# A change to a kernel

A Trainium2 kernel in Tile. Each change is traced through the code before it is run; then its result is given, and at the end why.

## The inputs

From the reference program:

~~~python
D_MODEL = 1024
BATCH = 1
SEQ = 2048
DEPTH = 1
D_MIX = D_MODEL
D_A = D_MIX // 2
D_B = D_MIX - D_A
CHUNK = 128
H_A = 4
HD_A = D_A // H_A
H_B = 4
HD_B = D_B // H_B
CONV_W = 31
D_FF = 4 * D_MODEL
IN_COLS = 2 * D_A + 2 * D_B
EPS = 1e-6
kernel_name = "hybrid_sgu_conformer_conv_block"
_drawn_inputs = setup_inputs
def setup_inputs(seed: int = 0) -> dict:
    key = jax.random.key(seed)
    ks = jax.random.split(key, 20)
    f32 = jnp.float32
    nrm = lambda k, shape, scale: jax.random.normal(k, shape, f32) * scale
    return {
        "x": jax.random.normal(ks[0], (BATCH, SEQ, D_MODEL), f32),
        "norm1_g": 1.0 + nrm(ks[1], (DEPTH, D_MODEL), 0.05),
        "w_in": nrm(ks[2], (DEPTH, D_MODEL, IN_COLS), D_MODEL ** -0.5),
        "sgu_ln_g": 1.0 + nrm(ks[3], (DEPTH, D_A), 0.05),
        "sgu_ln_b": nrm(ks[4], (DEPTH, D_A), 0.02),
        "sgu_w": nrm(ks[5], (DEPTH, H_A, CHUNK, CHUNK), CHUNK ** -0.5),
        "sgu_b": 1.0 + nrm(ks[6], (DEPTH, H_A, CHUNK), 0.1),
        "conv_w": nrm(ks[7], (DEPTH, CONV_W, D_B), CONV_W ** -0.5),
        "conv_b": nrm(ks[8], (DEPTH, D_B), 0.02),
        "conv_ln_g": 1.0 + nrm(ks[9], (DEPTH, D_B), 0.05),
        "conv_ln_b": nrm(ks[10], (DEPTH, D_B), 0.02),
        "w_out": nrm(ks[11], (DEPTH, D_MIX, D_MODEL), D_MIX ** -0.5),
        "norm2_g": 1.0 + nrm(ks[12], (DEPTH, D_MODEL), 0.05),
        "w_ff1": nrm(ks[13], (DEPTH, D_MODEL, D_FF), D_MODEL ** -0.5),
        "w_ff2": nrm(ks[14], (DEPTH, D_FF, D_MODEL), D_FF ** -0.5),
        "final_g": 1.0 + nrm(ks[15], (D_MODEL,), 0.05),
    }
def setup_inputs(seed=0):
    import zlib
    import numpy as np
    out = dict(_drawn_inputs(seed))
    spreads = {}
    factors = {'sgu_ln_g': 4.247,
     'sgu_ln_b': 24.792,
     'conv_b': 4.045,
     'conv_ln_b': 7.055,
     'conv_ln_g': 3.636,
     'sgu_b': 2.922}
    for name, (base, spread) in spreads.items():
        noise = np.random.default_rng([zlib.crc32(name.encode()), seed]).standard_normal(out[name].shape)
        drawn = base * np.exp(spread * noise) if base else spread * noise
        out[name] = __import__('jax').numpy.asarray(drawn.astype(out[name].dtype))
    for name, factor in factors.items():
        out[name] = (out[name] * factor).astype(out[name].dtype)
    return out
~~~

## The kernel

This version passes the check below.

~~~python
from contextlib import ExitStack
import concourse.bass as bass
import concourse.tile as tile
from concourse import mybir
from concourse.masks import make_identity
from concourse._compat import with_exitstack
F32 = mybir.dt.float32
F32R = mybir.dt.float32r
BF16 = mybir.dt.bfloat16
AF = mybir.ActivationFunctionType
ALU = mybir.AluOpType
P = 128
D = 1024
S = 2048
NB = 4
TB = 512
KD = D // P
NF = 32
TAPS = 31
HALO = TAPS - 1
EPS = 1e-6
V_G1, V_G2, V_LNG, V_LNB, V_CB, V_CG, V_CBE = 0, 8, 16, 20, 24, 28, 32
V_FG = 36
V_CW = 44
NV = V_CW + 4 * TAPS
CH = 2
W_SLOTS = 10
R_SLOTS = 2
A_SLOTS = 20
G_SLOTS = 17
T_SLOTS = 8
AHEAD = 3
LAG = 1.5
NUP = 3
TK = 3
SLACK = 2.0
class Clocked:
    def __init__(self, engine, cost):
        self.engine, self.cost, self.time = engine, cost, 0.0
    def __getattr__(self, name):
        op = getattr(self.engine, name)
        def call(out, *args, **kwargs):
            n = 1
            for d in out.shape[1:]:
                n *= d
            self.time += self.cost(n)
            return op(out, *args, **kwargs)
        return call
@with_exitstack
def hybrid_block_kernel(
    ctx: ExitStack,
    tc: tile.TileContext,
    x: bass.AP,
    xt: bass.AP,
    w_ct: bass.AP,
    w_v: bass.AP,
    w_o: bass.AP,
    w_1: bass.AP,
    w_2: bass.AP,
    sgu_wt: bass.AP,
    sgu_b: bass.AP,
    vecs: bass.AP,
    out: bass.AP,
):
    nc = tc.nc
    dve = Clocked(nc.vector, lambda n: 0.12 + n / 960.0)
    pe = Clocked(nc.tensor, lambda n: n / 2400.0)
    const = ctx.enter_context(tc.tile_pool(name="const", bufs=1))
    wpool = ctx.enter_context(tc.tile_pool(name="wpool", bufs=W_SLOTS))
    rpool = ctx.enter_context(tc.tile_pool(name="rpool", bufs=R_SLOTS))
    act = ctx.enter_context(tc.tile_pool(name="act", bufs=A_SLOTS))
    resid = ctx.enter_context(tc.tile_pool(name="resid", bufs=8))
    gpool = ctx.enter_context(tc.tile_pool(name="gpool", bufs=G_SLOTS))
    t2 = ctx.enter_context(tc.tile_pool(name="t2", bufs=T_SLOTS))
    small = ctx.enter_context(tc.tile_pool(name="small", bufs=4))
    ps_mm = ctx.enter_context(tc.tile_pool(name="ps_mm", bufs=4, space=bass.MemoryType.PSUM))
    ps_cv = ctx.enter_context(tc.tile_pool(name="ps_cv", bufs=2, space=bass.MemoryType.PSUM))
    ps_tp = ctx.enter_context(tc.tile_pool(name="ps_tp", bufs=2, space=bass.MemoryType.PSUM))
    def tmp(name, dtype=F32):
        return t2.tile([P, 512], dtype, tag="tmp", name=name)
    def held(name):
        return gpool.tile([P, HALO + TB], F32, tag="g", name=name)[:, :TB]
    def mm_tile(name):
        return ps_mm.tile([P, 512], F32, tag="mm", name=name)
    def tp_tile(name):
        return ps_tp.tile([P, 512], F32, tag="tp", name=name)
    def tiny(name, n=4):
        return small.tile([P, n], F32, tag=f"{name}{n}", name=name)
    def act_pair(name):
        return (act.tile([P, 1024], F32R, tag="act", name=f"{name}_hi"),
                act.tile([P, 1024], F32R, tag="act", name=f"{name}_lo"))
    def split(src, hi, lo):
        nc.scalar.copy(hi, src)
        nc.gpsimd.tensor_tensor(lo, src, hi.bitcast(F32), op=ALU.subtract)
    def halves(pair):
        return [(pair[0][:, a * 512:a * 512 + 512], pair[1][:, a * 512:a * 512 + 512])
                for a in range(2)]
    def mm3(ps, lhs, rhs, start, stop):
        (lh, ll), (rh, rl) = lhs, rhs
        pe.matmul(ps, lh, rh, start=start, stop=False)
        pe.matmul(ps, lh, rl, start=False, stop=False)
        pe.matmul(ps, ll, rh, start=False, stop=stop)
    def blk(hl, k):
        sl = slice(k * P, k * P + P)
        return hl[0][:, sl], hl[1][:, sl]
    def col_ap(c):
        return w_ct[c].rearrange("p k c -> p (k c)")
    stage_weights = {
        "g": [col_ap(c) for j in range(4) for c in (12 + j, 8 + j)],
        "v": [w_v[kp].rearrange("p a c -> p (a c)") for kp in range(4)]
        + [col_ap(j) for j in range(4)],
        "o": [w_o[d].rearrange("p k c -> p (k c)") for d in range(KD)],
        "f": [ap for c in range(NF // CH) for ap in
              [w_1[c * CH + f].rearrange("p k c -> p (k c)") for f in range(CH)]
              + [w_2[c * CH + f] for f in range(CH)]],
    }
    stream = [ap for stage in "vgvgvgovgofoof" for ap in stage_weights[stage]]
    raws, loaded = [], []
    taken = [0]
    def load_w(n):
        while len(raws) < min(n, len(stream)):
            raw = rpool.tile([P, 1024], F32, tag="raw", name="raw")
            nc.sync.dma_start(raw, stream[len(raws)])
            raws.append(raw)
    def prefetch(n):
        while len(loaded) < min(n, len(stream)):
            load_w(len(loaded) + 1)
            hi = wpool.tile([P, 1024], F32R, tag="w", name="w_hi")
            lo = wpool.tile([P, 1024], F32R, tag="w", name="w_lo")
            split(raws[len(loaded)], hi, lo)
            loaded.append((hi, lo))
            load_w(len(loaded) + R_SLOTS - 1)
    def next_w():
        prefetch(taken[0] + 1 + AHEAD)
        taken[0] += 1
        return loaded[taken[0] - 1]
    vec = const.tile([P, NV], F32, name="vec")
    nc.sync.dma_start(vec, vecs)
    ident = const.tile([P, P], F32, name="ident")
    make_identity(nc, ident)
    ones = const.tile([P, P], F32, name="ones")
    nc.vector.memset(ones, 1.0)
    nhalf = const.tile([P, 1], F32, name="nhalf")
    nc.vector.memset(nhalf, -0.5)
    wt = const.tile([P, 4, P], F32, name="wt")
    cbias = const.tile([P, 4, P], F32, name="cbias")
    def v(off, j):
        return vec[:, off + j:off + j + 1]
    def rsqrt(dst, src, mul):
        n = dst.shape[1]
        ve = tiny("ve")
        dve.tensor_scalar(ve[:, :n], src, mul, EPS, op0=ALU.mult, op1=ALU.add)
        nc.gpsimd.tensor_tensor(dst, ve[:, :n], nhalf.to_broadcast([P, n]), op=ALU.pow)
    waiting, chains, tails = [], [], []
    def conv_chain(j, g, dst):
        acc = ps_cv.tile([P, 512], F32, tag="cv", name="acc")
        c = None
        for k in range(TAPS):
            cw = V_CW + j * TAPS + k
            w = vec[:, cw:cw + 1]
            if k == 0:
                dve.tensor_scalar(acc, g[:, 0:TB], w, v(V_CB, j), op0=ALU.mult, op1=ALU.add)
            else:
                if k == TAPS - 1:
                    c = tmp("c")
                dve.scalar_tensor_tensor(
                    acc if c is None else c, g[:, k:k + TB], w, acc, op0=ALU.mult, op1=ALU.add)
            yield
        tails.append([dve.time + LAG, conv_tail(j, c, dst)])
    def conv_tail(j, c, dst):
        pt = tp_tile("ct")
        st = small.tile([P, 4, 6], F32, tag="st", name="st")
        mv = small.tile([P, 4, 2], F32, tag="mv", name="mv")
        rs = tiny("rs")
        for i in range(4):
            pe.transpose(pt[:, i * P:(i + 1) * P], c[:, i * P:(i + 1) * P], ident)
        for i in range(4):
            dve.bn_stats(st[:, i, :], pt[:, i * P:(i + 1) * P])
        for i in range(4):
            dve.bn_aggr(mv[:, i, :], st[:, i, :])
        rsqrt(rs, mv[:, :, 1], 1.0)
        yield dve.time + 2 * LAG
        for i in range(4):
            dve.tensor_scalar(
                c[:, i * P:(i + 1) * P], pt[:, i * P:(i + 1) * P], mv[:, i, 0:1],
                rs[:, i:i + 1], op0=ALU.subtract, op1=ALU.mult)
        yield dve.time + LAG
        pb = tp_tile("cb")
        for i in range(4):
            pe.transpose(pb[:, i * P:(i + 1) * P], c[:, i * P:(i + 1) * P], ident)
        y = held("y")
        nc.scalar.activation(y, pb, AF.Silu, scale=v(V_CG, j), bias=v(V_CBE, j))
        dst[4 + j] = y
        yield None
    def background():
        for t in list(tails):
            if pe.time >= t[0]:
                t[0] = next(t[1])
                if t[0] is None:
                    tails.remove(t)
        while dve.time < pe.time - SLACK:
            while len(chains) < 2 and waiting:
                chains.append(waiting.pop(0))
            if not chains:
                dve.time = max(dve.time, pe.time - SLACK)
                return
            ch = chains.pop(0)
            if next(ch, 0) != 0:
                chains.append(ch)
    h = [[] for _ in range(NB)]
    h2 = [[] for _ in range(NB)]
    parts = [[None] * KD for _ in range(NB)]
    mix = [[] for _ in range(NB)]
    xr = [[] for _ in range(NB)]
    acc = [[] for _ in range(NB)]
    queue = []
    def tick(n=2):
        while n and queue:
            if next(queue[0], 0) == 0:
                queue.pop(0)
            else:
                n -= 1
        background()
    def drain():
        while queue:
            if next(queue[0], 0) == 0:
                queue.pop(0)
    def norm1(b, r):
        ss = tiny("ss")
        xin = []
        def load(i):
            xin.append(act.tile([P, 1024], F32, tag="act", name="xin"))
            nc.sync.dma_start(xin[i], x[(4 * b + i) * P:(4 * b + i + 1) * P, :])
        load(0)
        for i in range(4):
            if i < 3:
                load(i + 1)
            yield
            junk = t2.tile([P, 1024], BF16, tag="tmp", name="junk")
            nc.scalar.activation(junk, xin[i], AF.Square, accum_out=ss[:, i:i + 1])
        rsqrt(r, ss, 1.0 / D)
    def spread(r, ps):
        dg = tmp("dg")
        n = r.shape[1]
        for i in range(n):
            dve.tensor_scalar_mul(dg[:, i * P:(i + 1) * P], ident, r[:, i:i + 1])
        yield
        pe.matmul(ps, ones, dg[:, :n * P], start=True, stop=True)
    def make_h(b, h):
        r = tiny("r1")
        yield from norm1(b, r)
        yield
        ps = tp_tile("rbc")
        yield from spread(r, ps)
        hf = []
        def load(k):
            hf.append(tmp("hf"))
            nc.sync.dma_start(hf[k], xt[b, k // 2, :, k % 2, :])
        load(0)
        for k in range(KD):
            if k < KD - 1:
                load(k + 1)
            yield
            if k % 2 == 0:
                pair = halves(act_pair("h"))
            dve.scalar_tensor_tensor(
                hf[k], hf[k], v(V_G1, k), ps, op0=ALU.mult, op1=ALU.mult)
            split(hf[k], *pair[k % 2])
            h.append(pair[k % 2])
    def split_mix(src, mix):
        pair = None
        for k in range(KD):
            if k % 2 == 0:
                pair = halves(act_pair("m"))
            split(src[k], *pair[k % 2])
            mix.append(pair[k % 2])
            yield
    def load_resid(b, kp):
        t = resid.tile([P, 1024], F32, tag="xr", name="xr")
        tc.keep_in_program_order(
            nc.sync.dma_start(t, xt[b, kp].rearrange("p a t -> p (a t)")))
        xr[b] += [t[:, 0:512], t[:, 512:1024]]
    def load_resids(b):
        for kp in range(4):
            load_resid(b, kp)
            yield
    def square_add(acc, src):
        sq = tmp("sq")[:, :src.shape[1]]
        nc.scalar.activation(sq, src, AF.Square)
        if not acc:
            acc.append(sq)
        else:
            nc.gpsimd.tensor_tensor(acc[0], acc[0], sq, op=ALU.add)
    def rms(acc, ps):
        yield
        n = ps.shape[1] // P
        pc = tp_tile("ssum")
        for i in range(n):
            pe.matmul(pc[:, i:i + 1], acc[0][:, i * P:(i + 1) * P], ones[:, 0:1],
                      start=True, stop=True)
        r = tiny("r1")[:, :n]
        rsqrt(r, pc[:, :n], 1.0 / D)
        yield
        yield from spread(r, ps)
    def make_h2(b):
        ps = tp_tile("rbc2")
        yield from rms(acc[b], ps)
        for k in range(KD):
            yield
            if k % 2 == 0:
                pair = halves(act_pair("h2"))
            hf = tmp("hf")
            tc.keep_in_program_order(dve.scalar_tensor_tensor(
                hf, xr[b][k], v(V_G2, k), ps, op0=ALU.mult, op1=ALU.mult))
            split(hf, *pair[k % 2])
            h2[b].append(pair[k % 2])
    def finish(b, acc, cols):
        n = cols.stop - cols.start
        ps = tp_tile("rbc3")[:, :n]
        yield from rms(acc, ps)
        for kp in range(4):
            o = act.tile([P, 2, n], F32, tag="act", name="o")
            for a in range(2):
                yield
                tc.keep_in_program_order(dve.scalar_tensor_tensor(
                    o[:, a, :], xr[b][2 * kp + a][:, cols], v(V_FG, 2 * kp + a), ps,
                    op0=ALU.mult, op1=ALU.mult))
            if b < 2:
                load_resid(b + 2, kp)
            nc.sync.dma_start(out[b, kp, :, :, cols], o)
    def columns(h, name):
        w = next_w()
        ps = mm_tile(name)
        for k in range(KD):
            mm3(ps, blk(w, k), h[k], k == 0, k == KD - 1)
        return ps
    halo = [None] * 4
    def stage_g(b, h, dst, late, r_rows=None):
        for j in range(4):
            pg = columns(h, "pg")
            sg = tmp("sg")
            if r_rows is None:
                nc.scalar.activation(sg, pg, AF.Sigmoid)
            else:
                dve.tensor_tensor(sg, pg, r_rows, op=ALU.mult)
                nc.scalar.activation(sg, sg, AF.Sigmoid)
                nc.gpsimd.tensor_tensor(sg, sg, r_rows, op=ALU.mult)
            if late:
                late.pop()()
            tick()
            pv = columns(h, "pv")
            g = gpool.tile([P, HALO + TB], F32, tag="g", name="g")
            if b == 0:
                nc.gpsimd.memset(g[:, :HALO], 0.0)
            else:
                nc.gpsimd.tensor_copy(g[:, :HALO], halo[j])
            dve.tensor_tensor(g[:, HALO:], pv, sg, op=ALU.mult)
            if b < NB - 1:
                halo[j] = small.tile([P, HALO], F32, tag="halo", name="halo", bufs=5)
                nc.gpsimd.tensor_copy(halo[j], g[:, TB:])
            waiting.append(conv_chain(j, g, dst))
            tick()
    def stage_v(b, h, dst, r=None):
        ps = [mm_tile("pvv") for _ in range(4)]
        for kp in range(4):
            w = halves(next_w())
            for i in range(4):
                for a in range(2):
                    k = 2 * kp + a
                    mm3(ps[i], blk(h[k], i), w[a], k == 0, k == KD - 1)
            tick()
        mv = small.tile([P, 4, 2], F32, tag="mv", name="vmv")
        rs = tiny("rs")
        gv = []
        for i in range(4):
            gv.append(tmp("gv"))
            nc.scalar.activation(
                gv[i], ps[i], AF.Gelu, scale=1.0 if r is None else r[:, i:i + 1])
            st = small.tile([P, 6], F32, tag="vst", name="vst")
            dve.bn_stats(st, gv[i])
            dve.bn_aggr(mv[:, i, :], st)
        rsqrt(rs, mv[:, :, 1], 1.0)
        r_rows = None
        if r is not None:
            pr = tp_tile("rbc")
            for _ in spread(r, pr):
                pass
            r_rows = held("r_rows")
            dve.tensor_copy(r_rows, pr)
        def gate(j, u):
            pm = tp_tile("sgu")
            for i in range(4):
                pe.matmul(
                    pm[:, i * P:(i + 1) * P], gv[i][:, j * P:(j + 1) * P], wt[:, j, :],
                    start=True, stop=True)
            pm3 = pm.rearrange("p (c t) -> p c t", t=P)
            dve.scalar_tensor_tensor(
                pm3, pm3, v(V_LNG, j), cbias[:, j:j + 1, :].to_broadcast([P, 4, P]),
                op0=ALU.mult, op1=ALU.add)
            dve.tensor_tensor(u, pm, u, op=ALU.mult)
            dst[j] = u
        late = []
        for j in range(4):
            pu = columns(h, "pu")
            u = held("u")
            if r_rows is not None:
                dve.tensor_tensor(u, pu, r_rows, op=ALU.mult)
            nc.scalar.activation(u, pu if r_rows is None else u, AF.Gelu)
            if j == 0:
                for i in range(4):
                    dve.tensor_scalar(
                        gv[i], gv[i], mv[:, i, 0:1], rs[:, i:i + 1],
                        op0=ALU.subtract, op1=ALU.mult)
            else:
                gate(*late.pop())
            late.append((j, u))
            tick()
        return [lambda: gate(*late.pop())], r_rows
    def stage_o(mix, xr, acc, n=2):
        for d in range(KD):
            ps = columns(mix, "po")
            dve.tensor_tensor(xr[d], ps, xr[d], op=ALU.add)
            square_add(acc, xr[d])
            tick(n)
    def stage_f(half, before_last):
        nchunk = NF // CH
        accs = [[], []]
        hts, xrs = h2[2 * half:2 * half + 2], xr[2 * half:2 * half + 2]
        def f_tiles():
            return [hl for _ in range(CH // 2) for hl in halves(act_pair("f"))]
        def up(w, t, fk, n=2):
            ps = mm_tile("pf")
            for k in range(KD):
                mm3(ps, blk(w, k), hts[t][k], k == 0, k == KD - 1)
            r = tmp("r")
            nc.scalar.activation(r, ps, AF.Relu)
            dve.scalar_tensor_tensor(r, ps, 0.0, r, op0=ALU.max, op1=ALU.mult)
            split(r, *fk)
            tick(n)
        def down(w2, t, fk, ticks=(3, 7), n=2, acc=None, cols=slice(0, TB), soon=False):
            lead = 4 if soon else 1
            for ds in [range(lead)] + [range(d, d + 1) for d in range(lead, KD)]:
                pss = [mm_tile("py")[:, :cols.stop - cols.start] for _ in ds]
                for f in range(CH):
                    fc = fk[f][0][:, cols], fk[f][1][:, cols]
                    for d, ps in zip(ds, pss):
                        mm3(ps, blk(w2[f], d), fc, f == 0, f == CH - 1)
                for d, ps in zip(ds, pss):
                    xs = xrs[t][d][:, cols]
                    dve.tensor_tensor(xs, ps, xs, op=ALU.add)
                    if acc is not None:
                        square_add(acc, xs)
                    if d in ticks:
                        tick(n)
        every = tuple(range(KD))
        for c in range(nchunk):
            first, last = c == 0, c == nchunk - 1
            w1 = [next_w() for _ in range(CH)]
            fk = [f_tiles(), f_tiles()]
            for f in range(CH):
                up(w1[f], 0, fk[0][f], 4 if first else 2)
            if first:
                w2 = [next_w() for _ in range(CH)]
                down(w2, 0, fk[0], n=4)
                drain()
            for f in range(CH):
                if last and half and f == CH - 1:
                    break
                up(w1[f], 1, fk[1][f])
            if first:
                down(w2, 1, fk[1])
                continue
            w2 = [next_w() for _ in range(CH)]
            if not last:
                for t in range(2):
                    down(w2, t, fk[t])
                continue
            before_last()
            acc = []
            down(w2, 0, fk[0], (1, 3, 5, 7), 3, acc)
            queue.append(finish(2 * half, acc, slice(0, TB)))
            if not half:
                acc = []
                down(w2, 1, fk[1], (1, 3, 5, 7), 6, acc)
                queue.append(finish(2 * half + 1, acc, slice(0, TB)))
                continue
            up(w1[CH - 1], 1, fk[1][CH - 1], NUP)
            for i in range(2):
                cols = slice(i * TB // 2, (i + 1) * TB // 2)
                acc = []
                down(w2, 1, fk[1], every[TK:] if i == 0 else every, 1, acc, cols, i == 0)
                queue.append(finish(2 * half + 1, acc, cols))
            drain()
    xk = []
    for kp in range(4):
        load_w(min(kp + 1, R_SLOTS))
        xk.append(act.tile([P, 1024], F32, tag="act", name="xk"))
        nc.sync.dma_start(xk[kp], xt[0, kp].rearrange("p a t -> p (a t)"))
    r0 = tiny("r1")
    stats = norm1(0, r0)
    next(stats)
    nc.sync.dma_start(wt, sgu_wt.rearrange("h s t -> s h t"))
    nc.sync.dma_start(cbias, sgu_b.unsqueeze(0).to_broadcast([P, 4, P]))
    nc.gpsimd.affine_select(
        out=wt, in_=wt, pattern=[[0, 4], [1, P]], compare_op=ALU.is_ge, fill=0.0,
        base=0, channel_multiplier=-1)
    for kp in range(4):
        prefetch(kp + 1)
        for a, hl in enumerate(halves(act_pair("h"))):
            xa = xk[kp][:, a * 512:a * 512 + 512]
            g1 = v(V_G1, 2 * kp + a)
            nc.scalar.activation(hl[0], xa, AF.Copy, scale=g1)
            dve.scalar_tensor_tensor(
                hl[1], xa, g1, hl[0].bitcast(F32), op0=ALU.mult, op1=ALU.subtract)
            h[0].append(hl)
    queue.append(stats)
    def make_cbias():
        for j in range(4):
            ps = tp_tile("rowsum")
            pe.matmul(ps[:, :P], ones, wt[:, j, :], start=True, stop=True)
            dve.scalar_tensor_tensor(
                cbias[:, j, :], ps[:, :P], v(V_LNB, j), cbias[:, j, :], op0=ALU.mult, op1=ALU.add)
            yield
    queue.append(make_cbias())
    late, r_rows = stage_v(0, h[0], parts[0], r0)
    queue.append(make_h(1, h[1]))
    stage_g(0, h[0], parts[0], late, r_rows)
    drain()
    late, _ = stage_v(1, h[1], parts[1])
    queue.append(make_h(2, h[2]))
    stage_g(1, h[1], parts[1], late)
    drain()
    late, _ = stage_v(2, h[2], parts[2])
    queue.append(split_mix(parts[0], mix[0]))
    queue.append(load_resids(0))
    stage_g(2, h[2], parts[2], late)
    drain()
    queue.append(make_h(3, h[3]))
    stage_o(mix[0], xr[0], acc[0])
    drain()
    queue.append(make_h2(0))
    late, _ = stage_v(3, h[3], parts[3])
    queue.append(split_mix(parts[1], mix[1]))
    queue.append(load_resids(1))
    stage_g(3, h[3], parts[3], late)
    drain()
    stage_o(mix[1], xr[1], acc[1])
    queue.append(make_h2(1))
    def to_second_half():
        queue.append(split_mix(parts[2], mix[2]))
    stage_f(0, to_second_half)
    queue.append(split_mix(parts[3], mix[3]))
    stage_o(mix[2], xr[2], acc[2], 3)
    drain()
    queue.append(make_h2(2))
    stage_o(mix[3], xr[3], acc[3])
    drain()
    queue.append(make_h2(3))
    stage_f(1, lambda: None)
    drain()
_INS = ["x", "xt", "w_ct", "w_v", "w_o", "w_1", "w_2", "sgu_wt", "sgu_b", "vecs"]
def kernel(x, norm1_g, w_in, sgu_ln_g, sgu_ln_b, sgu_w, sgu_b, conv_w, conv_b,
           conv_ln_g, conv_ln_b, w_out, norm2_g, w_ff1, w_ff2, final_g):
    import numpy as np
    import concourse.bacc as bacc
    from concourse.bass_utils import run_bass_kernel_spmd
    def c(a):
        return np.ascontiguousarray(a)
    xs = np.asarray(x)[0]
    wi, wo = np.asarray(w_in)[0], np.asarray(w_out)[0]
    w1, w2 = np.asarray(w_ff1)[0], np.asarray(w_ff2)[0]
    def cols(a):
        return np.asarray(a)[0].reshape(-1, P).T
    cw = np.asarray(conv_w)[0].reshape(TAPS, 4, P).transpose(2, 1, 0).reshape(P, 4 * TAPS)
    arrays = {
        "x": c(xs),
        "xt": c(xs.reshape(NB, TB, 4, 2, P).transpose(0, 2, 4, 3, 1)),
        "w_ct": c(wi.reshape(KD, P, 16, P).transpose(2, 1, 0, 3)),
        "w_v": c(wi[:, 512:1024].reshape(4, 2, P, 512).transpose(0, 2, 1, 3)),
        "w_o": c(wo.reshape(KD, P, KD, P).transpose(2, 1, 0, 3)),
        "w_1": c(w1.reshape(KD, P, NF, P).transpose(2, 1, 0, 3)),
        "w_2": c(w2.reshape(NF, P, D)),
        "sgu_wt": c(np.asarray(sgu_w)[0].transpose(0, 2, 1)),
        "sgu_b": c(np.asarray(sgu_b)[0]),
        "vecs": c(np.concatenate(
            [cols(a) for a in (norm1_g, norm2_g, sgu_ln_g, sgu_ln_b, conv_b, conv_ln_g, conv_ln_b)]
            + [np.asarray(final_g).reshape(-1, P).T, cw], axis=1)),
    }
    nc = bacc.Bacc("TRN2", target_bir_lowering=False, num_devices=1,
                   dynamic_dma_scratch_size=1024)
    args, ins = [], {}
    for name in _INS:
        a = arrays[name]
        ins[f"in_{name}"] = a
        args.append(nc.dram_tensor(f"in_{name}", a.shape, mybir.dt.from_np(a.dtype), kind="ExternalInput").ap())
    o = nc.dram_tensor("out_0", (NB, 4, P, 2, TB), F32, kind="ExternalOutput").ap()
    with tile.TileContext(nc, schedule_with_timeline_sim=True) as tc:
        hybrid_block_kernel(tc, *args, o)
    r = run_bass_kernel_spmd(nc, [ins], core_ids=[0])
    y = r.results[0]["out_0"].transpose(0, 4, 1, 3, 2)
    return c(y).reshape(1, S, D)
~~~

## The check

Each version is built for the chip and then run in the instruction-level simulator with its race detector on. The run must end, and the outputs must be finite and agree with the reference within bounds. A version can fail by a data race, a semaphore race, a deadlock, NaN or inf, wrong values, a read of memory that it has not written, or a refusal by the build. The simulator fills memory that was never written with NaN and refuses most reads of bytes that still belong to an earlier tile. Tile gives a tile its slot at its first write; tiles of one tag take their slots in the order in which the code first writes them, while other ready work may be reordered; a deadlock over slots is found when the kernel is built. The race detector takes semaphore waits and drains, with what follows from them, as order. Queue order serves between TensorE's matmuls and transposes, except in the row-tile case below; on another engine it does not order a compute instruction's write after an earlier compute instruction's read, whatever the distance. It also counts as data races, when nothing orders them, two engines on one PSUM bank and 32-partition quadrant, reads included; two matmuls from different row tiles of one tiling mode into one bank and quadrant; and two Pool instructions in which different Q7 cores both read or both write the same 16 partitions, the cores being counted from each operand's start partition. A wait on an engine's compute instruction covers its earlier compute instructions. Most reads of SBUF or PSUM bytes last written under another tensor's name are refused, padding included.

## Change 1, to the kernel above

~~~diff
--- before.py
+++ after.py
@@ -1,4 +1,5 @@
 from contextlib import ExitStack
+from itertools import chain
 import concourse.bass as bass
 import concourse.tile as tile
 from concourse import mybir
@@ -66,16 +67,25 @@
     dve = Clocked(nc.vector, lambda n: 0.12 + n / 960.0)
     pe = Clocked(nc.tensor, lambda n: n / 2400.0)
     const = ctx.enter_context(tc.tile_pool(name="const", bufs=1))
-    wpool = ctx.enter_context(tc.tile_pool(name="wpool", bufs=W_SLOTS))
-    rpool = ctx.enter_context(tc.tile_pool(name="rpool", bufs=R_SLOTS))
-    act = ctx.enter_context(tc.tile_pool(name="act", bufs=A_SLOTS))
-    resid = ctx.enter_context(tc.tile_pool(name="resid", bufs=8))
-    gpool = ctx.enter_context(tc.tile_pool(name="gpool", bufs=G_SLOTS))
-    t2 = ctx.enter_context(tc.tile_pool(name="t2", bufs=T_SLOTS))
     small = ctx.enter_context(tc.tile_pool(name="small", bufs=4))
-    ps_mm = ctx.enter_context(tc.tile_pool(name="ps_mm", bufs=4, space=bass.MemoryType.PSUM))
-    ps_cv = ctx.enter_context(tc.tile_pool(name="ps_cv", bufs=2, space=bass.MemoryType.PSUM))
-    ps_tp = ctx.enter_context(tc.tile_pool(name="ps_tp", bufs=2, space=bass.MemoryType.PSUM))
+    dram = ctx.enter_context(tc.tile_pool(name="dram", bufs=1, space=bass.MemoryType.DRAM))
+    mixer = ctx.enter_context(ExitStack())
+    def pool(stack, name, bufs, psum=False):
+        return stack.enter_context(tc.tile_pool(
+            name=name, bufs=bufs, reuse_waits="tile",
+            space=bass.MemoryType.PSUM if psum else bass.MemoryType.SB))
+    wpool = pool(mixer, "wpool", W_SLOTS)
+    rpool = pool(mixer, "rpool", R_SLOTS)
+    act = pool(mixer, "act", A_SLOTS)
+    resid = pool(mixer, "resid", 8)
+    gpool = pool(mixer, "gpool", G_SLOTS)
+    t2 = pool(mixer, "t2", T_SLOTS)
+    ps_mm = pool(mixer, "ps_mm", 4, True)
+    ps_cv = pool(mixer, "ps_cv", 2, True)
+    ps_tp = pool(mixer, "ps_tp", 2, True)
+    x1_d = dram.tile([NB, 4, P, 1024], F32, name="x1_d")
+    f_d = [dram.tile([8, 4, P, 2, TB], F32, name=f"f_d{i}") for i in range(2)]
+    w2_d = dram.tile([8, 7, P, 2, 2, 512], F32, name="w2_d")
     def tmp(name, dtype=F32):
         return t2.tile([P, 512], dtype, tag="tmp", name=name)
     def held(name):
@@ -110,11 +120,8 @@
         "v": [w_v[kp].rearrange("p a c -> p (a c)") for kp in range(4)]
         + [col_ap(j) for j in range(4)],
         "o": [w_o[d].rearrange("p k c -> p (k c)") for d in range(KD)],
-        "f": [ap for c in range(NF // CH) for ap in
-              [w_1[c * CH + f].rearrange("p k c -> p (k c)") for f in range(CH)]
-              + [w_2[c * CH + f] for f in range(CH)]],
     }
-    stream = [ap for stage in "vgvgvgovgofoof" for ap in stage_weights[stage]]
+    stream = [ap for stage in "vgvgvgovgooo" for ap in stage_weights[stage]]
     raws, loaded = [], []
     taken = [0]
     def load_w(n):
@@ -213,6 +220,8 @@
     mix = [[] for _ in range(NB)]
     xr = [[] for _ in range(NB)]
     acc = [[] for _ in range(NB)]
+    xt1 = [[] for _ in range(NB)]
+    r2 = [const.tile([P, 4], F32, name=f"r2_{b}") for b in range(NB)]
     queue = []
     def tick(n=2):
         while n and queue:
@@ -279,6 +288,7 @@
         t = resid.tile([P, 1024], F32, tag="xr", name="xr")
         tc.keep_in_program_order(
             nc.sync.dma_start(t, xt[b, kp].rearrange("p a t -> p (a t)")))
+        xt1[b].append(t)
         xr[b] += [t[:, 0:512], t[:, 512:1024]]
     def load_resids(b):
         for kp in range(4):
@@ -291,43 +301,14 @@
             acc.append(sq)
         else:
             nc.gpsimd.tensor_tensor(acc[0], acc[0], sq, op=ALU.add)
-    def rms(acc, ps):
+    def token_rms(acc, r):
         yield
-        n = ps.shape[1] // P
+        n = r.shape[1]
         pc = tp_tile("ssum")
         for i in range(n):
             pe.matmul(pc[:, i:i + 1], acc[0][:, i * P:(i + 1) * P], ones[:, 0:1],
                       start=True, stop=True)
-        r = tiny("r1")[:, :n]
         rsqrt(r, pc[:, :n], 1.0 / D)
-        yield
-        yield from spread(r, ps)
-    def make_h2(b):
-        ps = tp_tile("rbc2")
-        yield from rms(acc[b], ps)
-        for k in range(KD):
-            yield
-            if k % 2 == 0:
-                pair = halves(act_pair("h2"))
-            hf = tmp("hf")
-            tc.keep_in_program_order(dve.scalar_tensor_tensor(
-                hf, xr[b][k], v(V_G2, k), ps, op0=ALU.mult, op1=ALU.mult))
-            split(hf, *pair[k % 2])
-            h2[b].append(pair[k % 2])
-    def finish(b, acc, cols):
-        n = cols.stop - cols.start
-        ps = tp_tile("rbc3")[:, :n]
-        yield from rms(acc, ps)
-        for kp in range(4):
-            o = act.tile([P, 2, n], F32, tag="act", name="o")
-            for a in range(2):
-                yield
-                tc.keep_in_program_order(dve.scalar_tensor_tensor(
-                    o[:, a, :], xr[b][2 * kp + a][:, cols], v(V_FG, 2 * kp + a), ps,
-                    op0=ALU.mult, op1=ALU.mult))
-            if b < 2:
-                load_resid(b + 2, kp)
-            nc.sync.dma_start(out[b, kp, :, :, cols], o)
     def columns(h, name):
         w = next_w()
         ps = mm_tile(name)
@@ -416,81 +397,16 @@
             late.append((j, u))
             tick()
         return [lambda: gate(*late.pop())], r_rows
-    def stage_o(mix, xr, acc, n=2):
+    def stage_o(b, n=2):
+        mix_b, xr_b, acc_b = mix[b], xr[b], acc[b]
         for d in range(KD):
-            ps = columns(mix, "po")
-            dve.tensor_tensor(xr[d], ps, xr[d], op=ALU.add)
-            square_add(acc, xr[d])
+            ps = columns(mix_b, "po")
+            dve.tensor_tensor(xr_b[d], ps, xr_b[d], op=ALU.add)
+            square_add(acc_b, xr_b[d])
+            if d % 2:
+                nc.sync.dma_start(x1_d[b, d // 2], xt1[b][d // 2])
             tick(n)
-    def stage_f(half, before_last):
-        nchunk = NF // CH
-        accs = [[], []]
-        hts, xrs = h2[2 * half:2 * half + 2], xr[2 * half:2 * half + 2]
-        def f_tiles():
-            return [hl for _ in range(CH // 2) for hl in halves(act_pair("f"))]
-        def up(w, t, fk, n=2):
-            ps = mm_tile("pf")
-            for k in range(KD):
-                mm3(ps, blk(w, k), hts[t][k], k == 0, k == KD - 1)
-            r = tmp("r")
-            nc.scalar.activation(r, ps, AF.Relu)
-            dve.scalar_tensor_tensor(r, ps, 0.0, r, op0=ALU.max, op1=ALU.mult)
-            split(r, *fk)
-            tick(n)
-        def down(w2, t, fk, ticks=(3, 7), n=2, acc=None, cols=slice(0, TB), soon=False):
-            lead = 4 if soon else 1
-            for ds in [range(lead)] + [range(d, d + 1) for d in range(lead, KD)]:
-                pss = [mm_tile("py")[:, :cols.stop - cols.start] for _ in ds]
-                for f in range(CH):
-                    fc = fk[f][0][:, cols], fk[f][1][:, cols]
-                    for d, ps in zip(ds, pss):
-                        mm3(ps, blk(w2[f], d), fc, f == 0, f == CH - 1)
-                for d, ps in zip(ds, pss):
-                    xs = xrs[t][d][:, cols]
-                    dve.tensor_tensor(xs, ps, xs, op=ALU.add)
-                    if acc is not None:
-                        square_add(acc, xs)
-                    if d in ticks:
-                        tick(n)
-        every = tuple(range(KD))
-        for c in range(nchunk):
-            first, last = c == 0, c == nchunk - 1
-            w1 = [next_w() for _ in range(CH)]
-            fk = [f_tiles(), f_tiles()]
-            for f in range(CH):
-                up(w1[f], 0, fk[0][f], 4 if first else 2)
-            if first:
-                w2 = [next_w() for _ in range(CH)]
-                down(w2, 0, fk[0], n=4)
-                drain()
-            for f in range(CH):
-                if last and half and f == CH - 1:
-                    break
-                up(w1[f], 1, fk[1][f])
-            if first:
-                down(w2, 1, fk[1])
-                continue
-            w2 = [next_w() for _ in range(CH)]
-            if not last:
-                for t in range(2):
-                    down(w2, t, fk[t])
-                continue
-            before_last()
-            acc = []
-            down(w2, 0, fk[0], (1, 3, 5, 7), 3, acc)
-            queue.append(finish(2 * half, acc, slice(0, TB)))
-            if not half:
-                acc = []
-                down(w2, 1, fk[1], (1, 3, 5, 7), 6, acc)
-                queue.append(finish(2 * half + 1, acc, slice(0, TB)))
-                continue
-            up(w1[CH - 1], 1, fk[1][CH - 1], NUP)
-            for i in range(2):
-                cols = slice(i * TB // 2, (i + 1) * TB // 2)
-                acc = []
-                down(w2, 1, fk[1], every[TK:] if i == 0 else every, 1, acc, cols, i == 0)
-                queue.append(finish(2 * half + 1, acc, cols))
-            drain()
+        queue.append(token_rms(acc_b, r2[b]))
     xk = []
     for kp in range(4):
         load_w(min(kp + 1, R_SLOTS))
@@ -536,27 +452,297 @@
     stage_g(2, h[2], parts[2], late)
     drain()
     queue.append(make_h(3, h[3]))
-    stage_o(mix[0], xr[0], acc[0])
+    stage_o(0)
     drain()
-    queue.append(make_h2(0))
     late, _ = stage_v(3, h[3], parts[3])
     queue.append(split_mix(parts[1], mix[1]))
     queue.append(load_resids(1))
     stage_g(3, h[3], parts[3], late)
     drain()
-    stage_o(mix[1], xr[1], acc[1])
-    queue.append(make_h2(1))
-    def to_second_half():
-        queue.append(split_mix(parts[2], mix[2]))
-    stage_f(0, to_second_half)
-    queue.append(split_mix(parts[3], mix[3]))
-    stage_o(mix[2], xr[2], acc[2], 3)
+    stage_o(1)
+    while waiting or chains or tails:
+        pe.time += 1.0
+        background()
+    for b in (2, 3):
+        queue.append(split_mix(parts[b], mix[b]))
+        queue.append(load_resids(b))
+        drain()
+        stage_o(b)
     drain()
-    queue.append(make_h2(2))
-    stage_o(mix[3], xr[3], acc[3])
-    drain()
-    queue.append(make_h2(3))
-    stage_f(1, lambda: None)
+    mixer.close()
+    def fmm(ps, lhs, rhs, start, stop):
+        (lh, ll), (rh, rl) = lhs, rhs
+        for n, (a, b) in enumerate(((lh, rh), (lh, rl), (ll, rh))):
+            nc.tensor.matmul(ps, a, b, start=start and n == 0, stop=stop and n == 2,
+                             skip_group_check=True)
+    def combos_a(r11, r12, r21, r22, new):
+        s1 = new()
+        nc.vector.tensor_tensor(s1, r21, r22, op=ALU.add)
+        s3 = new()
+        nc.vector.tensor_tensor(s3, r11, r21, op=ALU.subtract)
+        yield 1, r11
+        yield 5, s1
+        s2 = new()
+        nc.vector.tensor_tensor(s2, s1, r11, op=ALU.subtract)
+        yield 6, s2
+        yield 2, r12
+        yield 7, s3
+        s4 = new()
+        nc.vector.tensor_tensor(s4, r12, s2, op=ALU.subtract)
+        yield 3, s4
+        yield 4, r22
+    up = ctx.enter_context(ExitStack())
+    hop = pool(up, "hop", 28)
+    xhp = pool(up, "xhp", 8)
+    wr = pool(up, "wr", 6)
+    ws = pool(up, "ws", 4)
+    wo = pool(up, "wo", 14)
+    t2 = pool(up, "t2f", 8)
+    ps_mm = pool(up, "ps_up", 6, True)
+    ps_tp = pool(up, "ps_tpu", 2, True)
+    ORDER = (1, 5, 6, 2, 7, 3, 4)
+    def split_w(src):
+        hi = wo.tile([P, 512], F32R, tag="wo", name="wo_hi")
+        lo = wo.tile([P, 512], F32R, tag="wo", name="wo_lo")
+        split(src, hi, lo)
+        return hi, lo
+    def load_raw(src):
+        raw = []
+        for i in range(4):
+            raw.append(wr.tile([P, 512], F32, tag="wr", name="wraw"))
+            nc.sync.dma_start(raw[i], src[i].rearrange("p j c -> p (j c)"))
+        return raw
+    def new_s():
+        return ws.tile([P, 512], F32, tag="ws", name="wsum")
+    def w1_ops(m, ops):
+        for i, src in combos_a(*load_raw(w_1[m]), new_s):
+            ops[i] = split_w(src)
+            yield
+    def w2_ops(m):
+        for i, src in combos_a(*load_raw(w_2[m]), new_s):
+            hi, lo = split_w(src)
+            for n, o in enumerate((hi, lo)):
+                nc.sync.dma_start(w2_d[m // 2, i - 1, :, n, m % 2, :], o.bitcast(F32))
+            yield
+    def h2_ops(pair, ops):
+        rb, xh = [], []
+        for t in range(2):
+            ps = tp_tile("rbc2")
+            for _ in spread(r2[2 * pair + t], ps):
+                pass
+            rb.append(t2.tile([P, 512], F32, tag="rb", name="rb", bufs=2))
+            nc.scalar.copy(rb[t], ps)
+        b = [[[None, None] for _ in range(2)] for _ in range(4)]
+        for j in range(4):
+            for t in range(2):
+                x = xhp.tile([P, 1024], F32, tag="xh", name="xh")
+                nc.sync.dma_start(x, x1_d[2 * pair + t, j])
+                for a in range(2):
+                    b[j][a][t] = x[:, a * 512:a * 512 + 512]
+        def norm(j, a, t):
+            nc.vector.scalar_tensor_tensor(
+                b[j][a][t], b[j][a][t], v(V_G2, 2 * j + a), rb[t], op0=ALU.mult, op1=ALU.mult)
+        def put(i, j, src):
+            o = hop.tile([P, 2, 512], F32R, tag="hop", name="hop")
+            nc.scalar.copy(o[:, 0, :], src)
+            eng = nc.vector if i in (2, 3, 4) else nc.gpsimd
+            eng.tensor_tensor(o[:, 1, :], src, o[:, 0, :].bitcast(F32), op=ALU.subtract)
+            ops[i][j] = (o[:, 0, :], o[:, 1, :])
+        def sub(out, a, b_):
+            nc.vector.tensor_tensor(out, a, b_, op=ALU.subtract)
+        for i in ORDER:
+            for j in range(4):
+                (b11, b12), (b21, b22) = b[j]
+                if i == 1:
+                    norm(j, 0, 0)
+                    put(1, j, b11)
+                elif i == 5:
+                    norm(j, 0, 1)
+                    sub(b11, b12, b11)
+                    put(5, j, b11)
+                elif i == 6:
+                    norm(j, 1, 1)
+                    sub(b11, b22, b11)
+                    put(6, j, b11)
+                elif i == 2:
+                    norm(j, 1, 0)
+                    put(2, j, b21)
+                elif i == 7:
+                    sub(b12, b22, b12)
+                    put(7, j, b12)
+                elif i == 3:
+                    put(3, j, b22)
+                else:
+                    sub(b11, b21, b11)
+                    put(4, j, b11)
+            yield
+    def relu2(pair, m, blk_, c, in_psum=False):
+        r = tmp("fr")
+        if in_psum:
+            nc.scalar.activation(r, c, AF.Relu)
+            nc.vector.scalar_tensor_tensor(r, c, 0.0, r, op0=ALU.max, op1=ALU.mult)
+        else:
+            nc.vector.scalar_tensor_tensor(r, c, 0.0, c, op0=ALU.max, op1=ALU.mult)
+        nc.sync.dma_start(f_d[pair][m // 2, blk_, :, m % 2, :], r)
+    def up_unit(pair, m, wops, hops, beside):
+        banks = {}
+        def product(i, bank, first, last):
+            if first:
+                banks[bank] = mm_tile("pf")
+            for j in range(4):
+                fmm(banks[bank], [o[:, j * P:(j + 1) * P] for o in wops[i]], hops[i][j],
+                    first and j == 0, j == 3)
+            return banks[bank]
+        def kept(name, ps):
+            t = tmp(name)
+            nc.scalar.copy(t, ps)
+            return t
+        def added(name, ps, t):
+            c = tmp(name)
+            nc.vector.tensor_tensor(c, ps, t, op=ALU.add)
+            return c
+        p1 = kept("p1", product(1, "y", True, False))
+        beside()
+        p5 = kept("p5", product(5, "z", True, False))
+        beside()
+        u2 = kept("u2", product(6, "y", False, False))
+        beside()
+        relu2(pair, m, 0, added("c11", product(2, "x", True, True), p1))
+        beside()
+        relu2(pair, m, 3, added("c22", product(7, "y", False, False), p5))
+        beside()
+        relu2(pair, m, 1, added("c12", product(3, "z", False, True), u2))
+        beside()
+        relu2(pair, m, 2, product(4, "y", False, True), True)
+        beside()
+    def step(gens):
+        for g in list(gens):
+            if next(g, 0) == 0:
+                gens.remove(g)
+    hops = [{i: [None] * 4 for i in ORDER} for _ in range(2)]
+    wops = [{} for _ in range(32)]
+    prep = [h2_ops(0, hops[0]), w1_ops(0, wops[0])]
+    for _ in range(8):
+        step(prep)
+    for n in range(32):
+        pair, m = divmod(n, 16)
+        if n < 31:
+            prep.append(w1_ops((n + 1) % 16, wops[n + 1]))
+        if n % 2:
+            prep.append(w2_ops(n // 2))
+        if n == 15:
+            prep.append(h2_ops(1, hops[1]))
+        up_unit(pair, m, wops[n], hops[pair], lambda: step(prep))
+        while prep and n % 2:
+            step(prep)
+    up.close()
+    resid = pool(ctx, "residf", 8)
+    fr = pool(ctx, "fr", 8)
+    fo = pool(ctx, "fo", 8)
+    w2o = pool(ctx, "w2o", 6)
+    act = pool(ctx, "outp", 4)
+    t2 = pool(ctx, "t2d", 6)
+    ps_mm = pool(ctx, "ps_dn", 7, True)
+    ps_tp = pool(ctx, "ps_tpd", 1, True)
+    DOWN = (1, 5, 6, 3, 7, 2, 4)
+    def f_ops(pair, n, ops, w2):
+        b = []
+        for i in (0, 1, 3, 2):
+            t = fr.tile([P, 1024], F32, tag="fr", name="fraw")
+            nc.sync.dma_start(t, f_d[pair][n, i].rearrange("p m t -> p (m t)"))
+            b.append(t)
+        b11, b12, b22, b21 = b
+        def sub(out, a, b_):
+            nc.vector.tensor_tensor(out, a, b_, op=ALU.subtract)
+        for i in DOWN:
+            w2[i] = w2o.tile([P, 2, 2, 512], F32R, tag="w2o", name="w2o")
+            nc.sync.dma_start(w2[i].bitcast(F32), w2_d[n, i - 1])
+            if i == 5:
+                sub(b11, b12, b11)
+            elif i == 6:
+                sub(b11, b22, b11)
+            elif i == 7:
+                sub(b12, b22, b12)
+            elif i == 4:
+                sub(b11, b21, b11)
+            src = {1: b11, 5: b11, 6: b11, 3: b22, 7: b12, 2: b21, 4: b11}[i]
+            o = fo.tile([P, 2, 2, 512], F32R, tag="fo", name="fo")
+            hi, lo = [o[:, k, :, :].rearrange("p m t -> p (m t)") for k in range(2)]
+            nc.scalar.copy(hi, src)
+            nc.gpsimd.tensor_tensor(lo, src, hi.bitcast(F32), op=ALU.subtract)
+            ops[i] = o
+            yield
+    STEPS = ([(1, j) for j in range(4)] + [(5, j) for j in range(3)] + [(6, j) for j in range(4)]
+             + [(3, j) for j in range(3)] + [(5, 3)] + [(7, j) for j in range(4)] + [(3, 3)]
+             + [(2, j) for j in range(4)] + [(4, j) for j in range(4)])
+    ADDS = {1: ("y", True, 0, 0), 5: ("z", True, 1, 1), 6: ("y", False, 0, 1),
+            3: ("z", False, 0, 1), 7: ("y", False, 1, 1), 2: ("x", True, 0, 0),
+            4: ("y", False, 1, 0)}
+    LAST = {(0, 0): 2, (1, 1): 7, (0, 1): 3, (1, 0): 4}
+    def rms(acc, ps):
+        r = tiny("r1")[:, :ps.shape[1] // P]
+        n = r.shape[1]
+        pc = mm_tile("ssum")
+        for i in range(n):
+            nc.tensor.matmul(pc[:, i:i + 1], acc[0][:, i * P:(i + 1) * P], ones[:, 0:1],
+                             start=True, stop=True)
+        rsqrt(r, pc[:, :n], 1.0 / D)
+        yield
+        yield from spread(r, ps)
+    def finish(b, acc):
+        ps = tp_tile("rbc3")
+        yield from rms(acc, ps)
+        for kp in range(4):
+            o = act.tile([P, 2, TB], F32, tag="act", name="o")
+            for a in range(2):
+                yield
+                nc.vector.scalar_tensor_tensor(
+                    o[:, a, :], xr[b][2 * kp + a], v(V_FG, 2 * kp + a), ps,
+                    op0=ALU.mult, op1=ALU.mult)
+            nc.sync.dma_start(out[b, kp], o)
+    xr = [[] for _ in range(NB)]
+    def load_x1(pair):
+        for kp in range(4):
+            for t in range(2):
+                b = 2 * pair + t
+                x = resid.tile([P, 1024], F32, tag="xr", name="xr1")
+                nc.sync.dma_start(x, x1_d[b, kp])
+                xr[b] += [x[:, 0:512], x[:, 512:1024]]
+    def down_chunk(pair, n, ops, w2, gens):
+        banks = {}
+        accs = [[], []]
+        done = [0, 0]
+        for i, j in STEPS:
+            bank, first, a, t = ADDS[i]
+            if first:
+                banks[bank, j] = mm_tile("py")
+            ps = banks[bank, j]
+            for m in range(2):
+                fmm(ps, [w2[i][:, k, m, j * P:(j + 1) * P] for k in range(2)],
+                    (ops[i][:, 0, m, :], ops[i][:, 1, m, :]), first and m == 0, m == 1)
+            x = xr[2 * pair + t][2 * j + a]
+            nc.vector.tensor_tensor(x, ps, x, op=ALU.add)
+            if n == 7 and LAST[a, t] == i:
+                square_add(accs[t], x)
+                done[t] += 1
+                if done[t] == 8:
+                    queue.append(finish(2 * pair + t, accs[t]))
+            if j == 3:
+                step(gens)
+            tick(1)
+    load_x1(0)
+    fops, w2s = [{} for _ in range(16)], [{} for _ in range(16)]
+    gens = [f_ops(0, 0, fops[0], w2s[0])]
+    for _ in range(3):
+        step(gens)
+    for n in range(16):
+        pair, c = divmod(n, 8)
+        if n == 8:
+            load_x1(1)
+        if n < 15:
+            nxt = f_ops((n + 1) // 8, (n + 1) % 8, fops[n + 1], w2s[n + 1])
+            gens.append(chain(gens.pop() if gens else iter(()), nxt))
+        down_chunk(pair, c, fops[n], w2s[n], gens)
     drain()
 _INS = ["x", "xt", "w_ct", "w_v", "w_o", "w_1", "w_2", "sgu_wt", "sgu_b", "vecs"]
 def kernel(x, norm1_g, w_in, sgu_ln_g, sgu_ln_b, sgu_w, sgu_b, conv_w, conv_b,
@@ -578,8 +764,8 @@
         "w_ct": c(wi.reshape(KD, P, 16, P).transpose(2, 1, 0, 3)),
         "w_v": c(wi[:, 512:1024].reshape(4, 2, P, 512).transpose(0, 2, 1, 3)),
         "w_o": c(wo.reshape(KD, P, KD, P).transpose(2, 1, 0, 3)),
-        "w_1": c(w1.reshape(KD, P, NF, P).transpose(2, 1, 0, 3)),
-        "w_2": c(w2.reshape(NF, P, D)),
+        "w_1": c(w1.reshape(4, 2, P, 16, 2, P).transpose(3, 4, 1, 2, 0, 5).reshape(16, 4, P, 4, P)),
+        "w_2": c(w2.reshape(16, 2, P, 4, 2, P).transpose(0, 4, 1, 2, 3, 5).reshape(16, 4, P, 4, P)),
         "sgu_wt": c(np.asarray(sgu_w)[0].transpose(0, 2, 1)),
         "sgu_b": c(np.asarray(sgu_b)[0]),
         "vecs": c(np.concatenate(
~~~

### Trace

1. The diff in order.
   - Imports `chain`. Pools move into a closable `mixer` stack with `reuse_waits="tile"`. DRAM tiles `x1_d`, `f_d` and `w2_d` appear.
   - The weight stream loses "f". `r2` const tiles and `xt1` appear.
   - `rms`/`make_h2`/`finish` become `token_rms`. `stage_o` stores residuals to `x1_d`, and `stage_f` goes.
   - The main sequence drains the convolution chains, runs `stage_o` for 2 and 3, then calls `mixer.close()`.
   - New up phase: pools `hop` 28, `xhp` 8, `wr` 6, `ws` 4, `wo` 14, `t2f` 8, six PSUM banks and two. Seven-product matmul with `combos_a`, `w1_ops`, `w2_ops`, `h2_ops`, `up_unit`.
   - New down phase: `residf`, `fr`, `fo`, `w2o`, `outp`, `t2d`, seven PSUM banks and one, `f_ops`, `down_chunk`, `finish`.
   - The host re-lays `w_1` and `w_2`.

2. Mixer end. Each `x1_d` row is stored at odd `d`, after both halves of `xt1[b][d // 2]` were added. The eight `resid` slots hold b=0 and 1; `load_resids(2)` comes after the stores of b=0, which are those tiles' last readers. The loop `while waiting or chains or tails` raises `pe.time` until the convolutions end, so `parts[3]` is full before `split_mix`. `token_rms` fills `r2[b]`, drained before the close. Nothing is left open here.

3. Is there space? Mixer: 40 + 8 + 80 + 32 + 36 + 16 = 212 KiB. Up: `hop` 112, `xhp` 32, `wr` 12, `ws` 8, `wo` 28, tmp 16, `rb` 4 = 212 KiB, the same 217,088 bytes. Const with four new padded tiles is 672 + 512 + 512 + 32 + 2048 + 2048 + 128 = 5,952 bytes; `small` is about 1,792 (four `tiny` tags 512, `st` 384, `mv` 128, `vst` 128, `halo` 640). The sum is 224,832 bytes. The active partition is 229,376 bytes and the kernel asks for a 1,024-byte scratch, so about 3.5 KB remain. The space closes.

4. Is the algebra right? Write S1=A21+A22, S2=S1−A11, S3=A11−A21, S4=A12−S2, T1=B12−B11, T2=B22−T1, T3=B22−B12. `combos_a` gives those S values. `h2_ops` does `sub(b11, b12, b11)`=T1, `sub(b11, b22, b11)`=T2, `sub(b12, b22, b12)`=T3, and `sub(b11, b21, b11)`=B21−T2, so product 4 is added with the sign already turned. Bank y collects P1, then P1+P6, then +P7, then +P4; z collects P5, then P5+P3; x holds P2. C11=P2+p1, C22=y+p5, C12=z+u2, C21=y. All four agree. The host transpose of `w_1` gives index 2r+a with r the feature half and a the input half, matching r11, r12, r21, r22.

5. Does accumulation after a mid-group read hold? The later `fmm` has `start=False` in a bank whose columns were written after the `start=True` matmul, so the written bits are set and it adds. The Trainium skill's page "PSUM — Partial Sum Buffer" says a synchronised read of a partial sum in mid-group is allowed. Tile orders the `kept` copy against the next matmul. This place closes.

6. Next, the weight preparation slots. How many `ws` tiles are live at once? One call to `combos_a` writes `s1` and `s3` before its first yield. `s2` comes at the third resume, and `s4` at the sixth. Start: `prep = [h2_ops(0, ...), w1_ops(0, ...)]`, eight steps, so both end alone. Trip n=0 appends `w1_ops(1)` only, and seven `beside()` calls run its seven yields. No overlap of two calls yet.

7. Trip n=1 appends `w1_ops(2)` and, since `n % 2`, `w2_ops(0)`. The first `step(prep)` finishes `w1_ops(1)`, then advances both new generators:
   - `w1_ops(2)`: four `wr` tiles, `ws` s1 and s3, split of r11.
   - `w2_ops(0)`: four `wr` tiles, `ws` s1' and s3', split of r11'.

   The second step splits s1 and s1'. The third runs `s2 = new()` and `tensor_tensor(s2, s1, r11, op=ALU.subtract)` for `w1_ops(2)`. That is the fifth `ws` tile against `ws = pool(up, "ws", 4)`.

8. Can one of the four be released before s2's write? s1 is an input of that write, so it is live until it ends. s3 is read by the split of operand 7, in the fifth step. s1' is read by the second generator's s2', whose first write follows s2 in the same tag. s3' is read by that generator's operand-7 split, also later.

9. Could reordering bring the s3 split forward and free its slot? Its `scalar.copy(hi, src)` is the first write of a `wo` tile. `wo` tiles are first written in code order, and the `wo_hi` tile of the operand-6 split, which reads s2, comes before it. That copy cannot run until s2 exists. s3' is held in the same way. So s2 waits for a slot, every slot waits for s2, and the cycle closes whatever engine order is chosen. Reading s3 early is not available under the order of first writes.

10. The `wr` pool gives a second cycle at the same place. With six slots, `w2_ops(0)` gets two raws from free slots and a third from r21 of the first call, whose last readers are s1 and s3. Its fourth raw needs r11 (read by s2), r12 (read by s4 and the operand-2 split) or r22 (operand-4 split, behind earlier `wo` tiles). But s1' reads r22', the fourth raw, and s2 must follow s1' in `ws` order. So s2 waits on s1', s1' on r22', r22' on s2. This does not depend on step 8.

11. Does the drain `while prep and n % 2` help? It runs only after the seven calls of `up_unit`, and it steps both generators the same way; it does not end one before the other begins. Every odd n below 31 has the same pair.

12. Remaining places, briefly. For `hop`, at n=15 the second pair's operand 1 is first written after product 1 of that trip in code, so its 28 slots turn over in use order. In `f_ops` the DRAM reads follow `f_d` and `w2_d` writes under the same names. `LAST` names the last product added to each output block in `STEPS`: 2, 7, 3 and 4, as its lines say. The down phase is never reached.

13. Weighing: the algebra, the space and the PSUM groups hold on the printed lines. The slot cycle on `ws`, with the one on `wr` beside it, stands at the first odd trip on every schedule, and a slot deadlock is found while building. The forecast is a deadlock.

Verdict before the run: it deadlocks (chance of passing: 6 in 100).

### Result

The version deadlocked.

~~~text
DeadlockException: Deadlock detected!
Tile wraw_5496 (needed by I-5497, InstDMACopy from kernel.py::513) is waiting for a slot of tag 'wr' of pool 'wr' (bufs=6); all of that tag's slots are held by wraw_5474, wraw_5476, wraw_5480, wraw_5490, wraw_5492, wraw_5494.
If the tiles on a line above must be live at the same time, raise bufs= for their tag or give some of them another tag.
  line 783, in kernel: with tile.TileContext(nc, schedule_with_timeline_sim=True) as tc:
~~~

## Trying a fix

Step 10 found it: `wraw_5496`, the refused eighth raw, meets `wr` with `bufs=6`, held by six raws of the two interleaved calls. A repair must run `w2_ops` after `w1_ops`; its `wo` pair then needs two slots beyond the fourteen that `wops` holds.

~~~diff
--- before.py
+++ after.py
@@ -495,7 +495,7 @@
     hop = pool(up, "hop", 28)
     xhp = pool(up, "xhp", 8)
-    wr = pool(up, "wr", 6)
-    ws = pool(up, "ws", 4)
-    wo = pool(up, "wo", 14)
+    wr = pool(up, "wr", 5)
+    ws = pool(up, "ws", 3)
+    wo = pool(up, "wo", 16)
     t2 = pool(up, "t2f", 8)
     ps_mm = pool(up, "ps_up", 6, True)
@@ -630,5 +630,5 @@
             prep.append(w1_ops((n + 1) % 16, wops[n + 1]))
         if n % 2:
-            prep.append(w2_ops(n // 2))
+            prep.append(chain(prep.pop(), w2_ops(n // 2)))
         if n == 15:
             prep.append(h2_ops(1, hops[1]))
~~~

One call at a time holds at most four raws and three sums, and `wo` carries fourteen live tiles plus one passing pair, so each first write finds a slot in program order. The pools still total 48 KiB. At n=31 `prep.pop()` returns the `w1_ops` generator of `wops[31]`, which stands at its last yield, and this is harmless. The risk left lies in the down phase, where `load_x1(1)` is written before `finish` has read the old tiles; its reordering appears free of a cycle. Chance of passing: 77 in 100.

The patched version passed the check.

The run confirms that one call after the other clears the deadlock, and that the later phases hold, `load_x1(1)` included; the patched version was not run on a chip. It cures the fault and gives up stepping `w2_ops` alternately with `w1_ops`. "A repair must run" is too strong: more `wr` and `ws` slots could serve, given space. `wo` at 16 was not tested alone, so "needs two slots" is unproven.

## Why change 1 failed

The check's rule decides: a tile gets its slot at its first write, and tiles of one tag are first written in code order. So the build stops when every slot of a tag is held and each release waits, directly or through another tag's order, on a tile that is itself waiting for one of those slots. Before the change `prefetch` split each `raw` tile before it loaded another into its slot, and `split` was its only reader, so no release waited on a later load.

On a chip. The build stops while the instructions are being ordered, so no program exists and nothing reaches a chip.

The trace in hindsight. The forecast of a deadlock was right, and step 10 decided it.

Step 8 names the readers rightly but takes all four `ws` tiles as written, and step 9's conclusion is false for this program. "every slot waits for s2" does not hold: s1' needs r22', which never gets a slot, so s1' and s3' are unwritten and s1 and s3 alone hold `ws` slots. That four-slot cycle would need more `wr` slots (not run). Step 13 ranks it first wrongly. The patched version, with `ws` at 3 and one call at a time, has neither cycle.

Step 3's "the same 217,088 bytes" fails for the mixer: 17 padded `gpool` tiles of 2,176 bytes make it 217,216. The space still closes.

The later pass bears out the algebra, the PSUM groups and the space; the patched up phase keeps its 212 KiB.

To carry over. When two generators that share small slot pools are stepped alternately, add up the tiles that both hold at once. Where the sum exceeds the slots of a tag, check whether every holder's release waits, directly or through the first-write order of another tag, on a tile that is itself waiting for one of those slots.
